# A change to a kernel

A Trainium2 kernel in raw Bass. Each change is traced through the code before it is run; then its result is given, and at the end why.

## The inputs

From the reference program:

~~~python
D_MODEL = 1024
BATCH = 1
SEQ = 256
DEPTH = 1
LRU_WIDTH = 512
LRU_BLOCKS = 8
LRU_BD = LRU_WIDTH // LRU_BLOCKS
LRU_C = 8.0
CONV_W = 4
DIFF_HEADS = 4
DIFF_HD = 64
DIFF_QBLK = 128
SWA_HEADS = 8
SWA_KV_HEADS = 2
SWA_GROUP = SWA_HEADS // SWA_KV_HEADS
SWA_HD = 64
WINDOW = 128
SWA_BLK = WINDOW
N_BRANCHES = 3
BRANCH_WIDTH = 512
REL_BUCKETS = 32
REL_MAX_DIST = 128
N_ATTN_HEADS = DIFF_HEADS + SWA_HEADS
N_EXPERTS = 32
TOP_K = 4
D_FF = 1024
SWIGLU_LIMIT = 7.0
SWIGLU_ALPHA = 1.702
MOE_BLK = 128
NORM_EPS = 1e-6
NEG_INF = -1e30
IN_SPLITS = (LRU_WIDTH, LRU_WIDTH,
             DIFF_HEADS * 2 * DIFF_HD, DIFF_HEADS * 2 * DIFF_HD, DIFF_HEADS * 2 * DIFF_HD,
             SWA_HEADS * SWA_HD, SWA_KV_HEADS * SWA_HD, SWA_KV_HEADS * SWA_HD,
             N_BRANCHES * D_MODEL)
IN_WIDTH = sum(IN_SPLITS)
MEM_LEN = 256
SSM_WIDTH = 512
SSM_GROUP = 16
SSM_GROUPS = SSM_WIDTH // SSM_GROUP
SSM_STATE = 64
DSA_HEADS = 8
DSA_HEAD_DIM = 64
IDX_HEADS = 4
IDX_DIM = 64
def setup_inputs(seed=0):
    out = dict(first_inputs(seed))
    for name, value in second_inputs(seed + 1).items():
        if name != "x":
            out[name + "_2"] = value
    return out
def setup_inputs(seed=0):
    import zlib
    import numpy as np
    out = dict(_drawn_inputs(seed))
    spreads = {}
    factors = {'norm_mix': 3.009,
     'lru_ba': 8.0,
     'lru_bx': 8.0,
     'diff_qnorm': 3.5,
     'diff_knorm': 8.0,
     'diff_subln': 3.221,
     'swa_qnorm': 6.079,
     'swa_knorm': 4.982,
     'swa_sinks': 5.72,
     'b1': 4.225,
     'b2': 5.015,
     'g_mem_2': 8.0,
     'lam_re_2': 200.0,
     'c_re_2': 175.616,
     'g_q_2': 30.292,
     'g_k_2': 28.281,
     'g_qm_2': 8.0,
     'g_km_2': 8.0,
     'b_expert_2': 34.092,
     'lam_im_2': 64.0,
     'log_dt_2': 64.0,
     'b_re_2': 64.0,
     'b_im_2': 64.0,
     'c_im_2': 64.0,
     'w_glu_2': 4.536,
     'g_ffn_2': 6.79,
     'b_group_2': 8.0}
    for name, (base, spread) in spreads.items():
        noise = np.random.default_rng([zlib.crc32(name.encode()), seed]).standard_normal(out[name].shape)
        drawn = base * np.exp(spread * noise) if base else spread * noise
        out[name] = jnp.asarray(drawn.astype(out[name].dtype))
    for name, factor in factors.items():
        out[name] = (out[name] * factor).astype(out[name].dtype)
    return out
~~~

## The kernel

This version passes the check below. Parts that the changes do not touch are left out, as marked.

~~~python
# ... lines 1 to 3 stand in the diff
import concourse.bass as bass
from concourse import mybir
ALU = mybir.AluOpType
ACT = mybir.ActivationFunctionType
F32 = mybir.dt.float32
I32 = mybir.dt.int32
AX = mybir.AxisListType.X
NSLOT = 10
RING = 8
# ... lines 13 to 47 left out
    def wait_ge(self, sem, value):
        if self.met.get(id(sem), 0) < value:
            self.e.wait_ge(sem, value)
            self.met[id(sem)] = value
# ... lines 52 to 59 left out
    def mark(self):
        return (self.sem, self.n)
def bc(ap, axis, shape):
    return ap.unsqueeze(axis).to_broadcast(shape)
# ... lines 64 to 74 left out
def build(nc, a, out, ctx):
    sem = lambda name: ctx.enter_context(nc.semaphore(name))
    s_pe, s_act, s_dve, s_pool = (sem(n) for n in ("s_pe", "s_act", "s_dve", "s_pool"))
    s_w = [sem(f"s_w{i}") for i in range(NSLOT)]
    s_x, s_c, s_c2, s_cv, s_vr, s_b, s_gb, s_g, s_wa = (
        sem(n) for n in ("s_x", "s_c", "s_c2", "s_cv", "s_vr", "s_b", "s_gb", "s_g", "s_wa"))
# ... lines 81 to 88 left out
    small = ctx.enter_context(nc.sbuf_tensor("small", [128, 108], F32))
    psum = ctx.enter_context(nc.psum_tensor("ps", [128, 4096], F32))
    banks = [psum[:, 512 * i:512 * i + 512] for i in range(8)]
    gd = nc.dram_tensor("bias_rows", (12, 384), F32).ap()
    pe, act, dve, pool, got, wts, slot, bank = (Marks(0) for _ in range(8))
    read = Marks((s_pe, 0))
    px, py, psp, pr = Marks(0), Marks(0), Marks(0), Marks(0)
    tables = (pe, act, dve, pool, got, wts, slot, bank, read, px, py, psp, pr)
    def A(off, *shape, part=None):
        n = int(np.prod(shape))
        return cut(ar[:, off:off + n] if part is None else ar[part[0]:part[1], off:off + n], shape)
    def RG_(i, off, *shape):
        n = int(np.prod(shape))
        if i >= RING:
            return A(MORE[i - RING] + off, *shape)
        return cut(ring[:, i * SLOT + off:i * SLOT + off + n], shape)
    def ps(*name):
        return banks[bank[name if len(name) > 1 else name[0]]]
# ... lines 107 to 109 left out
    X, XN, HT, Y, GMo, GFo, KMTo, VMo, CST, VCo, COL = (
        10832, 12880, 14928, 16976, 19024, 20048, 21072, 22096, 23120, 23760, 23888)
    MORE = (GMo, 6736)
    XV, XNV, YV = A(X, 2, 1024), A(XN, 2, 1024), A(Y, 2, 1024)
    HV = A(HT, 8, 256)
    GM, GF = A(GMo, 1024), A(GFo, 1024)
    KMT, VM = A(KMTo, 4, 256), A(VMo, 2, 512)
    ident, j8, ones, iota, upper = (A(CST + 128 * i, 128) for i in range(5))
    VC = A(VCo, 128)
# ... lines 119 to 126 left out
    b_router, sinks, nsink, mod = cols(32), cols(8), cols(8), cols(2, 16)
    A1, A2, cc, sp, spt, halfb = cols(8), cols(8), cols(8), cols(4), cols(4), cols(8)
    lam, g8, ssx, rx = cols(4), cols(1), cols(2), cols(2)
    ssm_, rm = cols(2), cols(2)
    POS = cols(2)
    cg = cols(16)
    craw, gmem = cg[:, 0:8], cg[:, 8:16]
    st_ = [small[:, 16 * i:16 * i + 16] for i in range(2)]
    nrm = small[:, 32:92]
# ... lines 136 to 138 left out
    vecs = [("b_ada0", r8(a["b_ada"][0, 0:2048]), 16),
# ... lines 140 to 143 left out
            ("lam", r8(a["lru_lambda"][0]), 4), ("g_mix", r8(a["g_mix_2"][0]), 8),
            ("g_ffn", r8(a["g_ffn_2"][0]), 8),
            ("d_skip", r8(a["d_skip_2"][0]), 4), ("subln", r8(a["diff_subln"][0]), 1),
            ("g_qm", r8(a["g_qm_2"][0]), 1), ("g_km", r8(a["g_km_2"][0]), 1),
# ... lines 148 to 152 left out
    NROW = row_at[0]
    vcol = lambda name, i=0, n=1: VC[:, rows[name] + i:rows[name] + i + n]
    VR = A(0, 128)
    OH, MK, GS, REL = A(128, 384, part=(0, 32)), A(512, 384, part=(0, 12)), A(896, 384, part=(0, 12)), A(
        1280, 12, part=(0, 32))
    LAMV, LJ = A(1296, 4, 64), A(1552, 2, 64)
# ... lines 159 to 165 left out
    B2, CT = A(HT, 1024, part=(32, 64)), A(HT + 1024, 256, part=(32, 64))
    MRG = [A(GMo + 128 * i, 128) for i in range(2)]
    DQ, DK, DV, SQ = (RG_(4, 1024 * i, 2, 512) for i in range(4))
# ... lines 169 to 181 stand in the diff
    HGR, ATB = A(2048, 8, 64), A(2560, 8, 128)
    ACB, YG_ = A(3584, 4, 256), A(4608, 4, 512)
    SB = A(6656, 1024).rearrange("p (e i b s) -> p e i b s", e=4, i=2, b=2)
# ... lines 185 to 208 left out
    LB = [RG_(3, 512 * i, 4, 128) for i in range(2)]
    LC = [RG_(3, 1024 + 512 * i, 4, 128) for i in range(2)]
    BD = [RG_(3, 2048 + 512 * i, 16, 2, 16) for i in range(2)]
    CR, CI = RG_(3, 3072, 4, 128), RG_(3, 3584, 4, 128)
    U, RT, QM = RG_(6, 0, 4, 256), RG_(6, 1024, 2, 896), RG_(6, 2816, 2, 512)
    S5S = ((ring, 3 * SLOT + 2048, 6 * SLOT + 1024), (ar, XN, Y))
    W5 = [[cut(m[:, o:o + 1024], (4, 256)) for o in (o0, o0 + 1024, o1, o1 + 1024)] for m, o0, o1 in S5S]
    YG, SGT = W5[0][2], W5[0][3]
    TC = RG_(6, 3072, 4, 256)
# ... lines 218 to 228 left out
    w_in, w_in2 = kpn(a["w_in"][0]), kpn(a["w_in_2"][0])
    w_ada = kpn(a["w_ada"][0])
# ... lines 231 to 236 stand in the diff
        held, turn, count = [None] * NSLOT, {}, [0] * NSLOT
        def fetch(name, src, *shape, lane):
            k = turn.get(lane, 0)
            turn[lane] = k + 1
            i = lane[k % len(lane)]
            if held[i] is not None:
                q.wait_ge(done, pe[("free",) + held[i]])
                if held[i][0] in ("w1", "w2"):
                    q.wait_ge(s_px, px[("free",) + held[i]])
                    q.wait_ge(s_py, py[("free",) + held[i]])
            q.e.dma_start(RG_(i, 0, *shape), src).then_inc(sems[i], 16)
            count[i] += 16
            held[i] = tag + name
            slot[tag + name], wts[tag + name] = i, count[i]
        def rest(name, src, *shape):
            q.e.dma_start(RG_(held.index(tag + name), SLOT // 2, *shape), src).then_inc(s_rest, 16)
        return fetch, rest
    def sync(q):
        fetch, rest = fetcher(q, s_w, s_pe)
        d1 = (0, 1, 2, 3)
        def ada(p, h):
            fetch(("ada", p, h), w_ada[:, :, 1024 * p + 512 * h:1024 * p + 512 * h + 512], 8, 512, lane=d1)
        def gate(c):
            fetch(("gate", 1, c), w_in[:, :, 3328 + 512 * c:3840 + 512 * c], 8, 512, lane=d1)
# ... lines 261 to 269 stand in the diff
        for name, c0, n in (("xr", 0, 512), ("gr", 512, 512), ("dq", 1024, 512), ("dk", 1536, 512),
                            ("dv", 2048, 512), ("sq", 2560, 512), ("skv", 3072, 256)):
            fetch((name,), w_in[:, :, c0:c0 + n], 8, n, lane=d1)
# ... lines 273 to 281 left out
        ada(4, 1)
        for h in range(2):
# ... lines 284 to 300 stand in the diff
            fetch((name,), w_in2[:, :, c0:c0 + n], 8, n, lane=d2)
        q.wait_ge(s_dve, dve["x2", 1])
# ... lines 303 to 306 left out
        got["lam"] = 48
        q.e.dma_start(BR, a["b_re_2"][0].rearrange("(j q) p h -> (q p) j h", q=2)).then_inc(s_bb, 16)
        q.e.dma_start(BI, a["b_im_2"][0].rearrange("(j q) p h -> (q p) j h", q=2)).then_inc(s_bb, 16)
        fetch(("u",), w_in2[:, :, 0:512], 8, 512, lane=d2)
# ... lines 311 to 319 left out
        got["bc"] = k
        def up(n, h, lane):
            w = (a["w_up_ssm_2"], a["w_up_dsa_2"], a["w_up_mem_2"])[n][0]
            fetch(("up", n, h), kpn(w)[:, :, HALF(h)], 4, 512, lane=lane)
        def out2(h, lane):
            fetch(("wo", 2, h), kpn(a["w_out_2"][0])[:, :, HALF(h)], 8, 512, lane=lane)
        for c in range(6):
            fetch(("gate", 2, c), w_in2[:, :, 1988 + 512 * c:2500 + 512 * c], 8, 512, lane=d2)
# ... lines 328 to 361 left out
        for h, tb in ((0, 0), (0, 1), (1, 0), (1, 1)):
            q.wait_ge(s_dve, dve["sum", 2, NE // 4 - 1, 0, tb, h])
            q.e.dma_start(out[0, 128 * tb:128 * tb + 128, HALF(h)], XV[:, tb, HALF(h)]).then_inc(s_out, 16)
        q.wait_ge(s_out, 64)
    class Tensor:
        def __init__(self, t, sems, tag=()):
            self.t, self.sems, self.tag, self.held, self.turn = t, sems, tag, {}, {}
        def claim(self, *name, lane=ALL):
            name = name if len(name) > 1 else name[0]
            k = self.turn.get(lane, 0)
            self.turn[lane] = k + 1
            i = lane[k % len(lane)]
            if i in self.held:
                self.t.wait_ge(*read[self.held[i]])
            self.held[i] = name
            bank[name] = i
            return banks[i]
        def weights(self, *name):
            name = self.tag + name
            self.t.wait_ge(self.sems[slot[name]], wts[name])
            return slot[name]
        def free(self, *name):
            pe[("free",) + self.tag + name] = self.t.n
        def sums(self, o, pairs):
            for i, (l, r) in enumerate(pairs):
                ins = self.t.e.matmul(o, l, r, start=(i == 0), stop=(i == len(pairs) - 1))
            return self.t(ins)
# ... lines 389 to 402 left out
    def tensor_ada(t, w, p, h, lane=ALL):
        W = RG_(w.weights("ada", p, h), 0, 8, 512)
# ... lines 405 to 411 left out
        w.free("ada", p, h)
    def tensor_ada_out(t, w, p, h, lane=ALL):
        b = w.claim("mod", p, h, lane=lane)
        t.wait_ge(s_dve, dve["mr", p, h])
        if p in (2, 5):
            for j in range(4):
                ins = t.e.matmul(b[:, TB(j)], ident[:, 32 * j:32 * j + 1].to_broadcast([128, 128]),
                                 (MR if p == 2 else MRG)[h], start=True, stop=True)
            pe["mod", p, h] = t(ins)
        else:
            pe["mod", p, h] = t(t.e.transpose(b[:, 0:128], MR[h], ident))
    def tensor_start(t, w):
        e = t.e
        t.wait_ge(s_c, 16)
# ... lines 426 to 455 stand in the diff
        for k in ks:
            b = w.claim(name, k)
            for tb in range(2):
                ins = t.e.transpose(b[:, TB(tb)], (XNV if src is None else src)[:, tb, TB(k)], ident)
            pe[name, k] = t(ins)
    def tensor_turned(t, w, name, tb, src):
        t.wait_ge(s_dve, dve["scaled", name, tb])
        for g in range(2):
            b = w.claim(name, tb, g)
            for i in range(4):
                ins = t.e.transpose(b[:, TB(i)], src[:, tb, TB(4 * g + i)], ident)
            pe[name, tb, g] = t(ins)
    def proj_f(t, w, name):
        W = RG_(w.weights(name), 0, 8, 512)
        for f in range(4):
            b = w.claim(name, f)
            pe[name, f] = w.sums(b[:, 0:256], [(W[:, k, TB(f)], HV[:, k, :]) for k in range(8)])
        w.free(name)
    def proj_r(t, w, name, n, after=None):
        W = RG_(w.weights(name), 0, 8, n)
        for tb in range(2):
# ... lines 477 to 479 left out
            pe[name, tb] = w.sums(b[:, 0:n], [(HV[:, k, TB(tb)], W[:, k, :]) for k in range(8)])
        w.free(name)
    def gate_half(t, w, blk, i):
        c, tb, half = i // 4, i // 2 % 2, i % 2
        if half == 0:
            w.claim("gate", blk, c, tb, lane=FILL)
        W = RG_(w.weights("gate", blk, c), 0, 8, 512)
# ... lines 487 to 489 left out
        if half == 1:
            pe["gate", blk, c, tb] = t(ins)
            if tb == 1:
                w.free("gate", blk, c)
    def turned(t, w, name, src, n):
        for c in range(n):
            b = w.claim(name, c, lane=REST)
            for tb in range(2):
                ins = t.e.transpose(b[:, TB(tb)], src[:, tb, TB(c)], ident)
            pe[name, c] = t(ins)
    def turn_p(t, w, blk, u, maps, kc):
        t.wait_ge(s_dve, dve["p", blk, u])
        b = w.claim("pt", blk, u, lane=(6,))
        for n, (i, c) in enumerate([(i, c) for i in maps for c in range(kc)]):
            ins = t.e.transpose(b[:, TB(n)], P[u % 2][:, i, TB(c)], ident)
        pe["pt", blk, u] = t(ins)
    def tensor_dense1(t, w):
        e = t.e
        t.wait_ge(s_dve, dve["xn"])
        tensor_features(t, w, "h1", ks=range(4))
        tensor_ada_out(t, w, 1, 1)
# ... lines 511 to 522 stand in the diff
        t.wait_ge(s_wa, got["wa"])
        for c in range(4):
            t.wait_ge(s_dve, dve["xc", c])
            for i, W in enumerate((WA, WX)):
                b = w.claim("lru", c, i)
                pe["lru", c, i] = w.sums(b[:, 0:256], [(W[:, c, :], XC[:, c, :])])
        proj_r(t, w, "dv", 512)
        proj_r(t, w, "sq", 512)
# ... lines 531 to 596 left out
    def tensor_out(t, w, blk):
# ... lines 598 to 602 left out
        t.wait_ge(s_act, act["mt", blk])
        W = [RG_(w.weights("wo", blk, h), 0, 8, 512) for h in range(2)]
        for tb in range(2):
# ... lines 606 to 614 left out
    TL1, TL2, HL, YL = (4, 5, 6), (3, 4, 5), (0, 1, 2), (6, 7)
# ... lines 616 to 641 left out
    def tensor_route(t, w, m, W, n, cap):
        b = w.claim("rt", m)
        t.wait_ge((s_rt, s_r2)[m - 1], got["rt", m])
# ... lines 645 to 670 left out
    def turned_picks(t, b, u, passes):
        for i, n in enumerate(passes):
            for tb in range(2):
                ins = t.e.transpose(b[:, TB(2 * i + tb)], SWB[:, n, tb, :, :].rearrange("p d s -> p (d s)"), ident)
        return ins
    def gather_pair(t, w, b, p, h, ks):
        e = 2 * p % 4
        for k in ks:
            n = w.sums(b[:, TB(k)], [(XNV[:, tb, TB(4 * h + k)], SB[:, e:e + 2, 0, tb, :]) for tb in range(2)])
        return n
    def gather_weights(t, w, u, lane):
        b = w.claim("swt", 2, u, lane=lane)
        t.wait_ge(s_dve, dve["sel", 2, u])
        for tb in range(2):
            ins = t.e.transpose(b[:, TB(tb)], SWB2[:, 0, tb, :], ident)
        pe["swt", 2, u] = t(ins)
    def gather_rows(t, w, u, lane):
        t.wait_ge(s_dve, dve["pick", 2, u])
        t.wait_ge(s_act, act["rows", 2])
        for h in range(2):
            b = w.claim("hg", 2, u, h, lane=lane)
            for k in range(4):
                pe["hg", 2, u, h, k] = w.sums(b[:, TB(k)], [(XNV[:, tb, TB(4 * h + k)], SB2[u % 2][:, tb, :])
# ... lines 694 to 697 left out
    def spread(t, w, u, lane):
        t.wait_ge(s_act, act["yg", 2, u, 0])
        for tb in range(2):
# ... lines 701 to 706 stand in the diff
        t.wait_ge(s_dve, dve["pick", 1, 1])
        t.wait_ge(s_act, act["rows", 1])
# ... lines 709 to 759 left out
        for u in range(NE):
# ... lines 761 to 876 left out
            px["l2", u] = x.n
            py["l2", u] = y.n
# ... lines 879 to 884 stand in the diff
        for tb in range(2):
            tensor_turned(t, w, "h3", tb, XNV)
        t.wait_ge(s_ssm, got["lam"])
        b = w.claim("lr")
        e.transpose(b[:, 0:16], lr, ident[0:16, 0:16])
        pe["lr"] = t(e.transpose(b[:, 16:32], li, ident[0:16, 0:16]))
        proj_r(t, w, "kqi", 452, "h3")
        proj_r(t, w, "q2", 512)
        def index(tb):
            for pr in range(2):
                for i in range(2):
                    r = slice(64 * i, 64 * i + 64)
                    b = w.claim("ix", tb, pr, i, lane=REST)
                    pe["ix", tb, pr, i] = w.sums(b[:, 0:256], [(QIT[r, pr, TB(tb)], KIT[r, :])])
# ... lines 899 to 913 left out
        for i in range(2):
# ... lines 915 to 920 left out
            t.wait_ge(s_bc, got["bc"])
# ... lines 922 to 1006 left out
        W = RG_(w.weights("glu"), 0, 4, 512)
# ... lines 1008 to 1092 left out
    def sync_past1(q):
        p_pe, p_act, p_dve, p_w = past_sems[0]
        with Region(q, 1, None) as r:
            r.e.dma_start(B1P, a["b1"][0]).then_inc(s_pb, 16)
            fetch, _ = fetcher(r, p_w, p_pe, ("past1",))
# ... lines 1098 to 1102 left out
    def sync_past2(q):
        p_pe, p_act, p_dve, p_w = past_sems[1]
        with Region(q, 2, None) as r:
            fetch, _ = fetcher(r, p_w, p_pe, ("past2",))
# ... lines 1107 to 1246 left out
    def mean_root(v, ss, width, name):
        dve["ms", name] = v(v.own.tensor_scalar(ss, ss, 1.0 / width, 1e-6, ALU.mult, ALU.add))
        v.wait_ge(s_act, act["root", name])
    def scaled_rows(v, dst, src, r):
        for tb in range(2):
            n = v(v.own.tensor_scalar(dst[:, tb, :], src[:, tb, :], r[:, tb:tb + 1], None, ALU.mult))
        return n
    def scaled_block(v, name, tb, dst, src):
        ss, r = ssx[:, tb:tb + 1], rx[:, tb:tb + 1]
        v.wait_ge(s_act, act["sq", name, tb])
# ... lines 1257 to 1273 left out
    def features(v, name, dst, A_, B_):
        for k in range(8):
            v.wait_ge(s_pe, pe[name, k])
            b = ps(name, k)[:, 0:256]
            if B_ is None:
                n = v(v.own.tensor_scalar(dst[:, k, :], b, A_[:, k:k + 1], None, ALU.mult))
            else:
                n = v(v.own.tensor_scalar(dst[:, k, :], b, A_[:, k:k + 1], B_[:, k:k + 1], ALU.mult, ALU.add))
            read[name, k] = v.mark()
        dve[name] = n
    def turned_v(v, name, dst, n, gain, after=None):
        for c in range(n):
            v.wait_ge(s_pe, pe[name, c] if after is None else after)
            k = v(v.own.tensor_scalar(dst[:, c, :], ps(name, c)[:, 0:256], gain, None, ALU.mult))
            read[name, c] = v.mark()
        return k
# ... lines 1290 to 1293 left out
    def vector_ada_out(v, p, h):
        v.wait_ge(s_pe, pe["mod", p, h])
        b = ps("mod", p, h)
        if p in (2, 5):
            v.wait_ge(s_gb, 32)
            g = (GM if p == 2 else GF)[:, HALF(h)]
            v(v.own.tensor_tensor(g, b[:, :], g, ALU.add))
        else:
            c = (p % 3) * 8 + 4 * h
            v(v.own.tensor_tensor(mod[:, p // 3, c:c + 4], b[:, 0:128:32],
                                  vcol("b_ada0" if p < 3 else "b_ada3", c, 4), ALU.add))
        read["mod", p, h] = v.mark()
    def vector_scale(v, A_, nm, p):
        v(v.own.scalar_tensor_tensor(out=A_, in0=mod[:, p, 8:16], scalar=1.0, in1=vcol(nm, 0, 8),
                                     op0=ALU.add, op1=ALU.mult))
    def vector_start(v):
        v.wait_ge(s_pe, pe["cg"])
        dve["cg"] = v(v.own.tensor_copy(cg, ps("cg")[:, 0:16]))
        read["cg"] = v.mark()
        v.wait_ge(s_act, act["c"])
# ... lines 1314 to 1350 stand in the diff
        vector_scale(v, A1, "norm_mix", 0)
    def vector_constants(v):
        v(v.own.tensor_scalar(halfb, vcol("ba", 0, 8), 0.5, None, ALU.mult))
        dve["halfb"] = v.n
        v.wait_ge(s_act, act["spt"])
        v(v.own.tensor_scalar(sp, vcol("lam", 0, 4), -1.0, 0.0, ALU.mult, ALU.max))
        v(v.own.tensor_tensor(sp, sp, spt, ALU.add))
        v(v.own.tensor_scalar(sp, sp, -4.0, None, ALU.mult))
        v(v.own.tensor_tensor(lam[:, 2:3], lam[:, 0:1], lam[:, 1:2], ALU.subtract))
        v(v.own.tensor_scalar(lam[:, 3:4], lam[:, 2:3], -1.0, -LAMBDA_INIT, ALU.mult, ALU.add))
        v(v.own.tensor_scalar(g8, vcol("subln"), 1.0 - LAMBDA_INIT, None, ALU.mult))
    def vector_softmax(v, blk, u, nk, scale, sink):
        st = st_[u % 2]
        v.wait_ge(s_pe, pe["s", blk, u])
        if blk == 1:
            n = u % 4
            bias = (bc(R[:, n, 0:nk][:, ::-1], 1, [128, 2, nk]) if u < 8 else
# ... lines 1368 to 1372 left out
            v(v.own.scalar_tensor_tensor(out=biased, in0=pair(1, u)[:, :, 0:nk], scalar=scale, in1=bias,
# ... lines 1374 to 1376 left out
            v(v.own.tensor_reduce(st[:, 0:2], biased, AX, ALU.max))
            scale = 1.0
        else:
            v(v.own.tensor_reduce(st[:, 0:2], pair(blk, u)[:, :, 0:nk], AX, ALU.max))
        if sink is None:
            dve["nb", blk, u] = v(v.own.tensor_scalar(st[:, 2:4], st[:, 0:2], -scale, None, ALU.mult))
        else:
            v(v.own.scalar_tensor_tensor(out=st[:, 2:4], in0=st[:, 0:2], scalar=-scale, in1=nsink[:, sink:sink + 2],
                                         op0=ALU.mult, op1=ALU.min))
            dve["nb", blk, u] = v(v.own.tensor_tensor(st[:, 8:10], sinks[:, sink:sink + 2], st[:, 2:4], ALU.add))
    def vector_weights(v, blk, u, nk, sink):
# ... lines 1388 to 1391 left out
        v(v.own.reciprocal(st[:, 6:8], st[:, 4:6]))
        for i in range(2):
            n = v(v.own.tensor_scalar(p[:, i, 0:nk], p[:, i, 0:nk], st[:, 6 + i:7 + i], None, ALU.mult))
# ... lines 1395 to 1402 stand in the diff
            v(v.own.tensor_scalar(x, XR[:, c, :], vcol("conv_w", 12 + c), vcol("conv_b", c), ALU.mult, ALU.add))
            for tap in range(3):
                d = 3 - tap
                dve_n = v(v.own.scalar_tensor_tensor(out=x[:, d:256], in0=XR[:, c, 0:256 - d],
                                                     scalar=vcol("conv_w", tap * 4 + c), in1=x[:, d:256],
# ... lines 1408 to 1410 left out
        v(v.own.scalar_tensor_tensor(out=XR, in0=XR, scalar=1.0, in1=bc(sp, 2, [128, 4, 256]),
                                     op0=ALU.add, op1=ALU.mult))
        dve["rg"] = v.n
        v(v.own.scalar_tensor_tensor(out=XC, in0=IG, scalar=1.0, in1=XC, op0=ALU.add, op1=ALU.mult))
        v.wait_ge(s_act, act["aa"])
        v(v.own.tensor_tensor(IG, AA, AA, ALU.mult))
        dve["mult"] = v(v.own.scalar_tensor_tensor(out=XR, in0=IG, scalar=1.0, in1=XR, op0=ALU.add, op1=ALU.mult))
        junk = A(Y, 32, 64)
        v.wait_ge(s_act, act["dk"])
        v(v.own.tensor_tensor(junk, DQK, DQK, ALU.mult))
        v(v.own.tensor_reduce(nrm[:, 0:32], junk, AX, ALU.add))
# ... lines 1422 to 1425 left out
        v(v.own.tensor_reduce(nrm[:, 32:48], junk[:, 0:16, :], AX, ALU.add))
        v(v.own.tensor_tensor(junk[:, 0:4, :], sk3, sk3, ALU.mult))
        v(v.own.tensor_reduce(nrm[:, 48:52], junk[:, 0:4, :], AX, ALU.add))
# ... lines 1429 to 1486 left out
        o3, j3 = (z.rearrange("p b (h w) -> p (b h) w", w=128) for z in (OTK, RG_(5, 2048, 2, 512)))
# ... lines 1488 to 1500 left out
        for tb in range(2):
# ... lines 1502 to 1531 left out
        v(v.own.scalar_tensor_tensor(out=RK, in0=rk, scalar=1.0, in1=SEL[m - 1], op0=ALU.add, op1=ALU.mult))
# ... lines 1533 to 1581 left out
    def vector_spread(v, u):
        order = [(tb, h) for tb in range(2) for h in range(2)]
        if u == NE // 4 - 1:
            order = [(tb, h) for h in range(2) for tb in range(2)]
        for tb, h in order:
            v.wait_ge(s_pe, pe["sp", 2, u, 0, tb, h])
            o = XV[:, tb, HALF(h)]
            dve["sum", 2, u, 0, tb, h] = v(v.own.tensor_tensor(o, ps("sp", 2, u, 0, tb, h)[:, :], o, ALU.add))
            read["sp", 2, u, 0, tb, h] = v.mark()
    def vector_quarters(v, u):
        v.wait_ge(s_pe, pe["sp", 1, u])
        v.wait_ge(s_ps, psp[u])
        for tb in range(2):
            for h in range(2):
                o, b = YV[:, tb, HALF(h)], ps("sp", 1, u, 2 * tb + h)[:, :]
                if u == 0:
                    v(v.own.tensor_copy(o, b))
# ... lines 1599 to 1604 stand in the diff
        v(v.own.memset(E, LOW))
        v.wait_ge(s_pe, pe["rt", 1, 1])
        v.wait_ge(s_b, got["b"])
        b = ps("rt", 1)[:, 0:128].rearrange("p (b n) -> p b n", b=2)[:, :, 0:32]
        v(v.own.tensor_tensor(E[:, :, 0:32], b, bc(b_router, 1, [128, 2, 32]), ALU.add))
        read["rt", 1] = v.mark()
        for tb in range(2):
# ... lines 1612 to 1614 left out
        for tb in range(2):
# ... lines 1616 to 1619 left out
        v(v.own.tensor_reduce(SM, CMB, AX, ALU.add))
        v(v.own.reciprocal(SM, SM))
        dve["cmb", 1] = v(v.own.tensor_tensor(CMB, CMB, bc(SM, 2, [128, 2, 32]), ALU.mult))
# ... lines 1623 to 1636 left out
        for u in range(NE):
# ... lines 1638 to 1644 left out
            for n in range(4):
# ... lines 1646 to 1661 left out
                    v.wait_ge(s_py, py["at", u - 1, 3])
                o = ACB[:, n, :].rearrange("p (r q) -> p q r", r=2)
                dve["ac", u, n] = v(v.own.tensor_tensor(o, lin.rearrange("p (q r) -> p q r", r=2),
# ... lines 1665 to 1670 stand in the diff
        v(v.own.tensor_scalar(k, k, MAGIC, None, ALU.add))
        v(v.own.tensor_scalar(k, k, MAGIC, None, ALU.subtract))
        for cst in (C1, C2, C3):
            v(v.own.scalar_tensor_tensor(out=ang, in0=k, scalar=-cst, in1=ang, op0=ALU.mult, op1=ALU.add))
        return v(v.own.tensor_scalar(ang, ang, 3.1415925, -3.1415925, ALU.min, ALU.max))
    def vector_dense2(v):
        for tb in range(2):
            v(v.own.tensor_tensor(YV[:, tb, :], YV[:, tb, :], GF, ALU.mult))
            dve["x2", tb] = v(v.own.tensor_tensor(XV[:, tb, :], XV[:, tb, :], YV[:, tb, :], ALU.add))
        for tb in range(2):
            scaled_block(v, "h3", tb, XNV, XV)
        for tb in range(2):
            features_block(v, "h3", tb, vcol("g_mix", 0, 8), None)
# ... lines 1684 to 1697 left out
        v.wait_ge(s_pos, got["pos"])
        v(v.own.tensor_copy(PR, PRI.bitcast(I32)))
        own = KD
        v(v.own.tensor_tensor(own, PR.rearrange("p (b q) -> p b q", b=2), bc(ident, 1, [128, 2, 128]), ALU.mult))
        v(v.own.tensor_reduce(POS, own, AX, ALU.add))
        for tb in range(2):
# ... lines 1704 to 1735 left out
        def rotate(h0, n):
            lo, hi = r4[:, :, h0:h0 + n, 0:32], r4[:, :, h0:h0 + n, 32:64]
            w1, w2 = (NJ[:, 896 * i:896 * i + 64 * n].rearrange("p (b h w) -> p b h w", b=2, w=32) for i in range(2))
            cs, sn = (bc(z, 2, [128, 2, n, 32]) for z in (CS, SN))
            v(v.own.tensor_tensor(w1, lo, sn, ALU.mult))
            v(v.own.tensor_tensor(w2, hi, sn, ALU.mult))
            v(v.own.tensor_tensor(lo, lo, cs, ALU.mult))
            v(v.own.tensor_tensor(lo, lo, w2, ALU.subtract))
            v(v.own.tensor_tensor(hi, hi, cs, ALU.mult))
            v(v.own.tensor_tensor(hi, hi, w1, ALU.add))
# ... lines 1746 to 1755 left out
        ss = nrm[:, 16:34]
# ... lines 1757 to 1798 left out
        def turn_in(c):
            m, o0, o1 = S5S[c % 2]
            step = (o1 - o0) // 256
# ... lines 1802 to 1877 left out
        for tb in range(2):
# ... lines 1879 to 1886 left out
    def vector_moe2(v):
# ... lines 1888 to 1891 left out
        v.wait_ge(s_r2, got["rt", 2])
# ... lines 1893 to 1896 left out
        for tb in range(2):
# ... lines 1898 to 1900 left out
        for tb in range(2):
# ... lines 1902 to 1908 left out
        for tb in range(2):
# ... lines 1910 to 1914 left out
        for tb in range(2):
# ... lines 1916 to 1951 left out
    def root(s, ss, name):
        s.wait_ge(s_dve, dve["ms", name])
        act["root", name] = s(s.own.activation(ss, ss, ACT.Sqrt))
    def root_block(s, name, tb, ready, junk):
        s.wait_ge(s_dve, ready)
        act["sq", name, tb] = s(s.own.activation(junk[:, tb, :], XV[:, tb, :], ACT.Square,
                                                 accum_out=ssx[:, tb:tb + 1]))
        root(s, ssx[:, tb:tb + 1], (name, tb))
    def squares(s, name, src, junk, ss):
        for tb in range(2):
            n = s(s.own.activation(junk[:, tb, :], src[:, tb, :], ACT.Square, accum_out=ss[:, tb:tb + 1]))
        act["sq", name] = n
    def scalar_start(s):
        e = s.e
        e.dma_start(CGR[0:8, :], r8(a["c"][0])).then_inc(s_cv, 16)
# ... lines 1967 to 1978 stand in the diff
            for o in range(0, 128, width):
# ... lines 1980 to 1985 stand in the diff
        few = [(REL, a["rel_bias"]), (OH, a["consts"][0:32, 384:768]), (MK, a["consts"][0:12, 768:1152]),
               (b_router, a["b_router"][0:1, :].partition_broadcast(128)),
               (LAMV, a["diff_lambda"][0:1].partition_broadcast(128)),
               (sinks, a["swa_sinks"][0:1, :].partition_broadcast(128))]
        for dst, src in few:
            e.dma_start(dst, src).then_inc(s_b, 16)
        got["b"] = 16 * len(few)
        s.wait_ge(s_pool, pool["wax"])
        k = 0
        for W, nm in ((WA, "lru_wa"), (WX, "lru_wx")):
            for hf in range(2):
                r = slice(64 * hf, 64 * hf + 64)
# ... lines 1998 to 2011 stand in the diff
        s.wait_ge(s_dve, dve["lam"])
        s(s.own.activation(lam[:, 0:2], lam[:, 0:2], ACT.Exp))
        act["spt"] = s(s.own.activation(spt, spt, ACT.Ln, bias=1.0))
        e.dma_start(gd, GS).then_inc(s_g, 16)
# ... lines 2016 to 2018 left out
        got["rt", 1] = 16
# ... lines 2020 to 2022 left out
    def scalar_rows(s, name, dst, n=512):
        for tb in range(2):
            s.wait_ge(s_pe, pe[name, tb])
            k = s(s.own.activation(dst[:, tb, :], ps(name, tb)[:, 0:n], ACT.Copy))
            read[name, tb] = s.mark()
        act[name] = k
    def scalar_gate(s, blk, g):
        c, tb = g // 2, g % 2
        s.wait_ge(s_pe, pe["gate", blk, c, tb])
        n = s(s.own.activation(GATE[c][:, tb, :], ps("gate", blk, c, tb)[:, :], ACT.Tanh, scale=0.5))
# ... lines 2033 to 2035 left out
    def scalar_exps(s, blk, u, nk, scale, sink):
# ... lines 2037 to 2054 left out
    def scalar_mt(s, blk):
        for k in range(8):
            s.wait_ge(s_pe, pe[f"mt{blk}", k])
# ... lines 2058 to 2060 left out
    def scalar_dense1(s):
        for name, dst in (("xr", XR), ("gr", GRT)):
# ... lines 2063 to 2081 left out
        for tb in range(2):
# ... lines 2083 to 2104 left out
        for tb in range(2):
            root_block(s, "h2", tb, dve["x1", tb, 1], YV)
        k = 16
        for dst, src in ((GQ, a["g_q_2"][0:1, :].partition_broadcast(128)),
                         (GK, a["g_k_2"][0:1, :].partition_broadcast(128)), (INV, a["consts"][:, 1408:1440])):
            s.e.dma_start(dst, src).then_inc(s_pos, 16)
# ... lines 2111 to 2143 left out
    def scalar_gather_pair(s, p, h):
# ... lines 2145 to 2148 left out
        act["hg", 1, p, h] = s(s.own.activation(HGB[p % 2][:, 4 * h:4 * h + 4, :],
                                                ps("hg", 1, p, h).rearrange("p (k s) -> p k s", k=4), ACT.Copy))
        read["hg", 1, p, h] = s.mark()
    def scalar_rest(s, u):
# ... lines 2153 to 2156 left out
        act["rest", u] = s(s.own.activation(HGR, ps("hr", u).rearrange("p (k s) -> p k s", k=8), ACT.Copy))
        read["hr", u] = s.mark()
    def scalar_gather_weights(s, u):
# ... lines 2160 to 2162 left out
        s(s.own.activation(SWT2[u % 2][:, 0:1, :], ps("swt", 2, u)[:, 0:256].rearrange("p (i q) -> p i q", i=1),
                           ACT.Copy))
        read["swt", 2, u] = s.mark()
    def scalar_gather(s, u, l1):
        scalar_gather_weights(s, u)
        for h in range(2):
            s.wait_ge(s_pe, pe["hg", 2, u, h, 3])
            if u > 1:
                s.wait_ge(s_pe, l1(u - 2))
            n = s(s.own.activation(HGB[u % 2][:, 4 * h:4 * h + 4, :],
# ... lines 2173 to 2178 stand in the diff
        for tb in range(2):
            n = s(s.own.activation(CMB[:, tb, :], E[:, tb, 0:32], ACT.Exp, bias=NM[:, tb:tb + 1]))
        act["cmb", 1] = n
# ... lines 2182 to 2187 left out
        def sigmoid(u, n):
            glu, _, sg = TM[n % 2]
            s.wait_ge(s_dve, dve["glu", u, n])
            act["sg", u, n] = s(s.own.activation(sg, glu, ACT.Sigmoid, scale=1.702))
        def evict(u, n):
# ... lines 2193 to 2199 left out
            act["yg", 1, u, n] = s(s.own.activation(YG_[:, n, :], ps("l2", u, n)[:, :], ACT.Copy))
            read["l2", u, n] = s.mark()
        for u in range(NE):
# ... lines 2203 to 2220 left out
            evict(u, 1)
            turned_act(s, u, 3, (3,))
# ... lines 2223 to 2228 stand in the diff
            s.wait_ge(s_pe, pe["at", u, k])
        elif k == 2:
# ... lines 2231 to 2237 left out
        for i, n in enumerate(passes):
            o = ATB.rearrange("p (s r) n -> p r s n", s=4)[:, :, :, 32 * n:32 * n + 32]
            m = s(s.own.activation(o, ps("at", u, k)[:, 256 * i:256 * i + 256].rearrange(
                "p (r s n) -> p r s n", r=2, s=4), ACT.Copy))
        read["at", u, k] = s.mark()
        act["at", u, k] = m
    def scalar_dense2(s):
        e = s.e
        for tb in range(2):
# ... lines 2247 to 2259 left out
        for tb in range(2):
# ... lines 2261 to 2268 left out
        def turn(name, dst, n):
            for c in range(n):
                s.wait_ge(s_pe, pe[name, c])
                o = dst if n == 1 else dst[:, c, :]
                k = s(s.own.activation(o, ps(name, c)[:, 0:256], ACT.Copy))
                read[name, c] = s.mark()
            return k
# ... lines 2276 to 2352 left out
        for tb in range(2):
# ... lines 2354 to 2356 left out
        for tb in range(2):
# ... lines 2358 to 2361 left out
        for tb in range(2):
# ... lines 2363 to 2390 left out
    def gpsimd(g):
# ... lines 2392 to 2400 left out
        while n < 256:
# ... lines 2402 to 2408 left out
            step = min(16, 512 // n)
# ... lines 2410 to 2482 left out
~~~

## The check

Each version is built for the chip and then run in the instruction-level simulator with its race detector on. The run must end, and the outputs must be finite and agree with the reference within bounds. A version can fail by a data race, a semaphore race, a deadlock, NaN or inf, wrong values, a read of memory that it has not written, or a refusal by the build. The simulator fills memory that was never written with NaN and refuses most reads of bytes that still belong to an earlier tile.

## Change 1, to the kernel above

~~~diff
--- before.py
+++ after.py
@@ -1,3 +1,4 @@
+import collections
 import math
 from contextlib import ExitStack
 import numpy as np
@@ -169,13 +170,15 @@
     DQK = RG_(4, 0, 32, 64)
     SQT, SK2, KT2, OTK = RG_(4, 0, 4, 256), RG_(4, 1024, 2, 256), RG_(4, 1536, 2, 256), RG_(4, 3072, 2, 512)
     XR, XC, IG, AA = (RG_(5, 1024 * i, 4, 256) for i in range(4))
-    KM, KMJ = RG_(5, 2048, 2, 512), RG_(5, 3072, 2, 512)
     R, GRT = RG_(6, 0, 12, 256), RG_(6, 3072, 4, 256)
     QT, KT = A(XN, 4, 256), A(XN + 1024, 4, 256)
     P = [A(Y + 512 * i, 2, 256) for i in range(2)]
     PT = [A(Y + 1024 + 512 * i, 4, 128) for i in range(2)]
     MG, MT = A(Y, 2, 1024), A(XN, 8, 256)
-    MEMT = A(Y, 8, 256)
+    memory_rows = lambda: RG_(slot["mem",], 0, 2, 1024)
+    memory_junk = lambda: RG_(slot["mem",], 2048, 2, 1024)
+    memory_features = lambda: RG_(slot["mem",], 2048, 8, 256)
+    memory_keys = lambda: [RG_(slot["mem",], 1024 * i, 2, 512) for i in range(2)]
     OTMP = [A(2048 + 512 * i, 512) for i in range(2)]
     XS = A(0, 2, 1024)
     HGB = [A(1024 * i, 8, 128) for i in range(2)]
@@ -231,6 +234,7 @@
     wkv = kpn(a["w_mem_kv_2"][0])
     LATE = {1: (2, 1), 5: (3, 0), 9: (3, 1)}
     LATE_BIAS = 14
+    MEMORY = 21
     HALF = lambda h: slice(512 * h, 512 * h + 512)
     TB = lambda tb: slice(128 * tb, 128 * tb + 128)
     def fetcher(q, sems, done, tag=()):
@@ -261,9 +265,6 @@
         def branch(n):
             for h in range(2):
                 fetch(("br", n, h), kpn(a["w_branch"][0, n])[:, :, HALF(h)], 4, 512, lane=d1)
-        fetch(("mem",), a["mem_2"][0].rearrange("(b p) d -> p b d", p=128), 2, 1024, lane=d1)
-        for h in range(2):
-            fetch(("kv", h), wkv[:, :, HALF(h)], 8, 512, lane=d1)
         for p in range(2):
             for h in range(2):
                 ada(p, h)
@@ -284,17 +285,28 @@
             fetch(("wo", 1, h), kpn(a["w_out"][0])[:, :, HALF(h)], 8, 512, lane=d1)
         ada(5, 0)
         ada(5, 1)
-        m1 = (7, 4, 5, 6, 0, 1, 2, 3)
+        order = collections.deque((7, 4, 5, 6, 0, 1, 2, 3))
+        def turn():
+            order.rotate(-1)
+            return (order[-1],)
         q.wait_ge(s_pe, pe["br", 1, 1, 1])
         q.wait_ge(s_dve, dve["od"])
         for u in range(NE):
             w1, w2 = a["w1"][0, u], a["w2"][0, u]
             for c in range(4):
                 fetch(("w1", u, c), w1[256 * c:256 * c + 256, :].rearrange("(p r) n -> p r n", r=2), 2, 2048,
-                      lane=m1)
+                      lane=turn())
             for g in range(2):
                 fetch(("w2", u, g), w2[512 * g:512 * g + 512, :].rearrange("(s p r) n -> p s r n", s=2, r=2),
-                      2, 2, 1024, lane=m1)
+                      2, 2, 1024, lane=turn())
+            if u == MEMORY:
+                memory = order.popleft()
+                fetch(("mem",), a["mem_2"][0].rearrange("(b p) d -> p b d", p=128), 2, 1024, lane=(memory,))
+            if u in (MEMORY + 2, MEMORY + 3):
+                h = u - MEMORY - 2
+                fetch(("kv", h), wkv[:, :, HALF(h)], 8, 512, lane=turn())
+            if u == MEMORY + 4:
+                order.append(memory)
         sync_past1(q)
         d2 = (0, 1, 2)
         for name, c0, n in (("kqi", 1024, 452), ("q2", 512, 512), ("qm", 1476, 512)):
@@ -426,30 +438,13 @@
         t.wait_ge(s_cv, 32)
         b = w.claim("cg")
         pe["cg"] = t(e.transpose(b[:, 0:16], CGR, ident[0:16, 0:16]))
-        MX = RG_(w.weights("mem"), 0, 2, 1024)
-        t.wait_ge(s_dve, dve["mn"])
-        for k in range(8):
-            b = w.claim("mt", k)
-            for tb in range(2):
-                ins = e.transpose(b[:, TB(tb)], MX[:, tb, TB(k)], ident)
-            pe["mt", k] = t(ins)
-        w.free("mem")
-        t.wait_ge(s_dve, dve["mt"])
-        for h in range(2):
-            W = RG_(w.weights("kv", h), 0, 8, 512)
-            for tb in range(2):
-                b = w.claim("kv", h, tb)
-                pe["kv", h, tb] = w.sums(b[:, :], [(MEMT[:, k, TB(tb)], W[:, k, :]) for k in range(8)])
-            w.free("kv", h)
-        t.wait_ge(s_vr, got["vr"])
-        b = w.claim("vc")
-        pe["vc"] = t(e.transpose(b[:, 0:NROW], VR[0:NROW, :], ident[0:NROW, 0:NROW]))
-        t.wait_ge(s_b, got["b"])
-        b = w.claim("gs")
-        pe["gs"] = w.sums(b[0:12, 0:384], [(REL, OH)])
         chunks = [(p, h) for p in range(2) for h in range(2)]
         for n, (p, h) in enumerate(chunks):
             tensor_ada(t, w, p, h)
+            if n == 0:
+                t.wait_ge(s_vr, got["vr"])
+                b = w.claim("vc")
+                pe["vc"] = t(e.transpose(b[:, 0:NROW], VR[0:NROW, :], ident[0:NROW, 0:NROW]))
             if n:
                 tensor_ada_out(t, w, *chunks[n - 1])
     def tensor_features(t, w, name, src=None, ks=range(8)):
@@ -511,12 +506,9 @@
         tensor_features(t, w, "h1", ks=range(4, 8))
         t.wait_ge(s_dve, dve["h1"])
         proj_f(t, w, "xr")
-        t.wait_ge(s_dve, dve["km"])
-        for c in range(4):
-            b = w.claim("kmt", c)
-            for tb in range(2):
-                ins = e.transpose(b[:, TB(tb)], KM[:, tb, TB(c)], ident)
-            pe["kmt", c] = t(ins)
+        t.wait_ge(s_b, got["b"])
+        b = w.claim("gs")
+        pe["gs"] = w.sums(b[0:12, 0:384], [(REL, OH)])
         proj_f(t, w, "gr")
         proj_r(t, w, "dq", 512)
         proj_r(t, w, "dk", 512)
@@ -701,6 +693,30 @@
             for h in range(2):
                 b = w.claim("sp", 2, u, 0, tb, h, lane=lane)
                 pe["sp", 2, u, 0, tb, h] = w.sums(b[:, :], [(SWT2[u % 2][:, 0, TB(tb)], YG2[:, HALF(h)])])
+    def tensor_memory(t, w, step):
+        if step == 1:
+            t.wait_ge(s_dve, dve["mn"])
+            for k in range(8):
+                b = w.claim("mt", k, lane=TL1)
+                for tb in range(2):
+                    ins = t.e.transpose(b[:, TB(tb)], memory_rows()[:, tb, TB(k)], ident)
+                pe["mt", k] = t(ins)
+        if step in (2, 3):
+            h = step - 2
+            t.wait_ge(s_dve, dve["mt"])
+            W = RG_(w.weights("kv", h), 0, 8, 512)
+            for tb in range(2):
+                b = w.claim("kv", h, tb, lane=TL1)
+                pe["kv", h, tb] = w.sums(b[:, :], [(memory_features()[:, k, TB(tb)], W[:, k, :]) for k in range(8)])
+            w.free("kv", h)
+        if step == 4:
+            t.wait_ge(s_dve, dve["km"])
+            for c in range(4):
+                b = w.claim("kmt", c, lane=TL1)
+                for tb in range(2):
+                    ins = t.e.transpose(b[:, TB(tb)], memory_keys()[0][:, tb, TB(c)], ident)
+                pe["kmt", c] = t(ins)
+            w.free("mem")
     def tensor_moe1(t, w):
         e = t.e
         tensor_route(t, w, 1, WR1, 32, 128)
@@ -879,6 +895,7 @@
             for g in range(2):
                 w.free("w2", u, g)
                 px["free", "w2", u, g], py["free", "w2", u, g] = x.n, y.n
+            tensor_memory(t, w, u - MEMORY)
         spread1(NE - 1, counts[NE - 1])
     def tensor_dense2(t, w):
         e = t.e
@@ -1314,37 +1331,17 @@
         v(v.own.scalar_tensor_tensor(out=cc, in0=cc, scalar=1.0, in1=craw, op0=ALU.add, op1=ALU.mult))
         v(v.own.tensor_scalar(cc, cc, 0.5, None, ALU.mult))
         dve["cb"] = v(v.own.tensor_copy(CB, bc(cc, 2, [128, 8, 32])))
-        MX = RG_(slot["mem",], 0, 2, 1024)
-        v.wait_ge(s_act, act["sq", "mem"])
-        mean_root(v, ssm_, 1024.0, "mem")
-        v(v.own.reciprocal(rm, ssm_))
-        dve["mn"] = scaled_rows(v, MX, MX, rm)
-        features(v, "mt", MEMT, gmem, None)
         v.wait_ge(s_act, act["sq", "x"])
         mean_root(v, ssx, 1024.0, "x")
         v(v.own.reciprocal(rx, ssx))
         dve["xn"] = scaled_rows(v, XNV, XV, rx)
-        v.wait_ge(s_act, act["kv"])
-        k3, j3 = (z.rearrange("p b (h w) -> p (b h) w", w=128) for z in (KM, KMJ))
-        ss = nrm[:, 0:8]
-        v(v.own.tensor_tensor(j3, k3, k3, ALU.mult))
-        v(v.own.tensor_reduce(ss, j3, AX, ALU.add))
-        mean_root(v, ss, 128.0, "km")
-        v(v.own.reciprocal(ss, ss))
-        dve["km"] = v(v.own.tensor_tensor(k3, k3, bc(ss, 2, [128, 8, 128]), ALU.mult))
-        v.wait_ge(s_pe, pe["vc"])
-        dve["vc"] = v(v.own.tensor_copy(VC[:, 0:NROW], ps("vc")[:, 0:NROW]))
-        read["vc"] = v.mark()
-        v.wait_ge(s_b, got["b"])
-        v.wait_ge(s_pe, pe["gs"])
-        dve["gs"] = v(v.own.tensor_tensor(GS, ps("gs")[0:12, 0:384], MK, ALU.add))
-        read["gs"] = v.mark()
-        v(v.own.tensor_scalar(nsink, sinks, -1.0, None, ALU.mult))
-        v(v.own.tensor_tensor(LJ, LAMV[:, 0:4:2, :], LAMV[:, 1:4:2, :], ALU.mult))
-        dve["lam"] = v(v.own.tensor_reduce(lam[:, 0:2], LJ, AX, ALU.add))
         chunks = [(p, h) for p in range(2) for h in range(2)]
         for n, (p, h) in enumerate(chunks):
             vector_ada(v, p, h)
+            if n == 0:
+                v.wait_ge(s_pe, pe["vc"])
+                dve["vc"] = v(v.own.tensor_copy(VC[:, 0:NROW], ps("vc")[:, 0:NROW]))
+                read["vc"] = v.mark()
             if n:
                 vector_ada_out(v, *chunks[n - 1])
         vector_ada_out(v, *chunks[-1])
@@ -1395,8 +1392,14 @@
         dve["p", blk, u] = n
     def vector_dense1(v):
         features(v, "h1", HV, A1, mod[:, 0, 0:8])
+        v.wait_ge(s_b, got["b"])
+        v.wait_ge(s_pe, pe["gs"])
+        dve["gs"] = v(v.own.tensor_tensor(GS, ps("gs")[0:12, 0:384], MK, ALU.add))
+        read["gs"] = v.mark()
+        v(v.own.tensor_scalar(nsink, sinks, -1.0, None, ALU.mult))
+        v(v.own.tensor_tensor(LJ, LAMV[:, 0:4:2, :], LAMV[:, 1:4:2, :], ALU.mult))
+        dve["lam"] = v(v.own.tensor_reduce(lam[:, 0:2], LJ, AX, ALU.add))
         vector_constants(v)
-        turned_v(v, "kmt", KMT, 4, vcol("g_km"))
         for c in range(4):
             v.wait_ge(s_act, act["xr", c])
             x = XC[:, c, :]
@@ -1599,6 +1602,25 @@
                 else:
                     v(v.own.tensor_tensor(o, b, o, ALU.add))
                 read["sp", 1, u, 2 * tb + h] = v.mark()
+    def vector_memory(v, step):
+        if step == 0:
+            v.wait_ge(s_act, act["sq", "mem"])
+            mean_root(v, ssm_, 1024.0, "mem")
+            v(v.own.reciprocal(rm, ssm_))
+            dve["mn"] = scaled_rows(v, memory_rows(), memory_rows(), rm)
+        if step == 1:
+            features(v, "mt", memory_features(), gmem, None)
+        if step == 2:
+            v.wait_ge(s_act, act["kv"])
+            k3, j3 = (z.rearrange("p b (h w) -> p (b h) w", w=128) for z in memory_keys())
+            ss = nrm[:, 0:8]
+            v(v.own.tensor_tensor(j3, k3, k3, ALU.mult))
+            v(v.own.tensor_reduce(ss, j3, AX, ALU.add))
+            mean_root(v, ss, 128.0, "km")
+            v(v.own.reciprocal(ss, ss))
+            dve["km"] = v(v.own.tensor_tensor(k3, k3, bc(ss, 2, [128, 8, 128]), ALU.mult))
+        if step == 4:
+            turned_v(v, "kmt", KMT, 4, vcol("g_km"))
     def vector_moe1(v):
         features_block(v, "h2", 1, A2, mod[:, 1, 0:8])
         vector_ada(v, 5, 0)
@@ -1665,6 +1687,7 @@
                                                         sg.rearrange("p (q r) -> p q r", r=2), ALU.mult))
                 if n == 0 and u == LATE_BIAS:
                     biases()
+            vector_memory(v, u - MEMORY)
         vector_quarters(v, NE - 1)
     def vector_angles(v, ang, k):
         v(v.own.tensor_scalar(k, ang, 1.0 / TWO_PI, None, ALU.mult))
@@ -1967,12 +1990,6 @@
         e.dma_start(CGR[8:16, :], r8(a["g_mem_2"][0])).then_inc(s_cv, 16)
         e.dma_start(A(CST, 384), a["consts"][:, 0:384]).then_inc(s_c, 16)
         e.dma_start(XV, a["x"][0].rearrange("(b p) d -> p b d", p=128)).then_inc(s_x, 16)
-        s.wait_ge(s_dve, dve["cg"])
-        act["c"] = s(s.own.activation(cc, craw, ACT.Tanh, scale=0.5))
-        MX = RG_(slot["mem",], 0, 2, 1024)
-        s.wait_ge(s_w[slot["mem",]], wts["mem",])
-        squares(s, "mem", MX, YV, ssm_)
-        root(s, ssm_, "mem")
         k = 0
         for name, src, n in vecs:
             width = 64 if name in ("dqn", "dkn", "sqn", "skn") else 128
@@ -1980,6 +1997,8 @@
                 e.dma_start(VR[rows[name]:rows[name] + n, o:o + width], src).then_inc(s_vr, 16)
                 k += 16
         got["vr"] = k
+        s.wait_ge(s_dve, dve["cg"])
+        act["c"] = s(s.own.activation(cc, craw, ACT.Tanh, scale=0.5))
         s.wait_ge(s_x, 16)
         squares(s, "x", XV, XNV, ssx)
         root(s, ssx, "x")
@@ -1998,14 +2017,6 @@
                 e.dma_start(W[r, :, r], a[nm][0].rearrange("(c h) i j -> h i c j", h=2)[hf]).then_inc(s_wa, 16)
                 k += 16
         got["wa"] = k
-        for h, dst in ((0, KM), (1, VM)):
-            for tb in range(2):
-                s.wait_ge(s_pe, pe["kv", h, tb])
-                n = s(s.own.activation(dst[:, tb, :], ps("kv", h, tb)[:, :], ACT.Copy))
-                read["kv", h, tb] = s.mark()
-            if h == 0:
-                act["kv"] = n
-                root(s, nrm[:, 0:8], "km")
         s.wait_ge(s_dve, dve["vc"])
         s(s.own.activation(spt, vcol("lam", 0, 4), ACT.Abs))
         s(s.own.activation(spt, spt, ACT.Exp, scale=-1.0))
@@ -2173,6 +2184,20 @@
                                    ps("hg", 2, u, h)[:, :].rearrange("p (k s) -> p k s", k=4), ACT.Copy))
             read["hg", 2, u, h] = s.mark()
         act["hg", 2, u] = n
+    def scalar_memory(s, step):
+        if step == 0:
+            s.wait_ge(s_w[slot["mem",]], wts["mem",])
+            squares(s, "mem", memory_rows(), memory_junk(), ssm_)
+            root(s, ssm_, "mem")
+        if step in (2, 3):
+            h = step - 2
+            for tb in range(2):
+                s.wait_ge(s_pe, pe["kv", h, tb])
+                n = s(s.own.activation((memory_keys()[0], VM)[h][:, tb, :], ps("kv", h, tb)[:, :], ACT.Copy))
+                read["kv", h, tb] = s.mark()
+            if h == 0:
+                act["kv"] = n
+                root(s, nrm[:, 0:8], "km")
     def scalar_moe1(s):
         scalar_rows1(s, 0)
         s.wait_ge(s_dve, dve["nm", 1])
@@ -2223,6 +2248,7 @@
             scalar_turned(s, u, 3)
             for n in (2, 3):
                 evict(u, n)
+            scalar_memory(s, u - MEMORY)
         s.e.dma_start(PRI.bitcast(I32), a["positions_2"][0:1, :].partition_broadcast(128)).then_inc(s_pos, 16)
     def turned_act(s, u, k, passes):
         if k < 2:
~~~

### Trace

1. Hunks in order.
 - `collections` is imported.
 - `KM, KMJ, MEMT` go. Lambdas address ring slot `slot["mem",]`: rows at 0, junk and features at 2048, two key buffers at 0 and 1024.
 - `MEMORY = 21`.
 - `sync`: early mem/kv fetches go. `m1` becomes a deque, with mem fetched at u=21, kv at u=23 and 24, and the slot returned at u=25.
 - `tensor_start`: memory work goes and `vc` follows the first ada. `gs` moves after `xr` in dense1.
 - New `tensor_memory`, on banks `TL1` = (4,5,6).
 - DVE: memory leaves `vector_start`, `vc` follows `vector_ada` 0, `gs`/`nsink`/`lam` move into dense1, and `vector_memory` is new.
 - ACT: vecs DMAs issue before the `cg` wait. Memory work moves to `scalar_memory`.

2. Deque. `turn()` rotates left and returns the last entry, so trips give 7,4,5,6,0,1,2,3, the same as `m1`. Each expert makes 6 fetches. After u=21 there are 132, and 132 mod 8 = 4, so the deque reads (0,1,2,3,7,4,5,6). `popleft` gives slot 0. Its last holder is fetch 124, which is u=20's `w2` g=0. `fetch` waits on its `s_pe`, `s_px` and `s_py` free marks, so the old 4096 floats are dead before the mem DMA.

3. Rotation of seven. u=22 takes 1,2,3,7,4,5. u=23 takes 6,1,2,3,7,4, then kv0 takes 5 (holder w2,22,1). u=24 takes 6,1,2,3,7,4, then kv1 takes 5, held by kv0 and freed by `w.free("kv", h)` at the end of PE's u=23. u=25 takes 6,1,2,3,7,4, then slot 0 is appended. u=26 starts at 5, freed by kv1. u=27 takes 4, then 0, held by `("mem",)`, whose free comes at PE's u=25. Every awaited mark belongs to an earlier PE trip, so the sync queue does not wait on PE work that needs a later fetch. With 32 experts, u=25 is inside the loop.

4. Could slot 0 be overwritten while another engine still uses it? The free mark is PE's only. ACT's junk write precedes `act["sq","mem"]`. DVE's features precede `dve["mt"]`. The DVE key square into buffer 1 precedes `dve["km"]`. PE waits on `dve["km"]` before the kmt transposes, then frees. kv1's reads of the features come earlier in PE order, and the Trainium skill says matmuls complete in program order. The chain covers all users.

5. Inside the slot: rows 0..2048; junk 2048..4096, then features over it (8*256 = 2048). DVE writes features only after `act["sq","mem"]`, reached through step 0. ACT writes keys over the rows after `pe["kv",0,tb]`, which follows the eight row transposes on PE. DVE's junk keys at 1024..2048 come after `act["kv"]`. The order holds, and the sizes fit 4096, the size the `w2` fetch uses.

6. First touch after the DMA. ACT waits `s_w[slot["mem",]]` for `wts["mem",]`. DVE comes after ACT, and PE after `dve["mn"]`. Can a later increment of `s_w[0]` meet ACT's wait? The next DMA on slot 0 waits on `("free","mem")`, which depends on this ACT wait through `mn`. No semaphore race.

7. Handshakes.
 - Step 0 (u=21): ACT squares, DVE `ms`, ACT root, DVE `mn`. Both engines stand at their loop ends and each waits on the other's preceding step.
 - Step 1 (u=22): PE transposes k=0..7 on three banks. k=3 waits on DVE's read of k=0, and DVE is at its own u=22 tail.
 - Step 2 (u=23): PE kv0, ACT copies, DVE `ms` "km", ACT root, DVE `km`.
 - Step 3: kv1, ACT copies to `VM`.
 - Step 4: PE waits `km`, kmt, DVE writes `KMT`.
 The printed order has no cycle.

8. Banks. Might the new claims on 4,5,6 hit a live bank? `claim` waits `read[self.held[i]]`, and `mt`, `kv`, `kmt` all get read marks from `features`, `scalar_memory` and `turned_v`. The remaining risk is a previous holder read only in a later DVE or ACT trip, which would deadlock at the tail. `spread1(NE - 1, ...)` after the PE loop pairs with `vector_quarters(v, NE - 1)` after the DVE loop, so those reads lag no more than their writes. The lanes of the rest are in left-out lines; nothing printed shows such a holder.

9. Persistent operands. `gmem`, `ssm_`, `rm` are own columns, and `vcol("g_km")` lies in `VC`, still read in dense2 as `g_mix`. `nrm[:, 0:8]` is rewritten by DVE before ACT roots it. `KMT` and `VM` were already kept live through moe1 by the earlier version, so their bytes are reserved there. They are now written by u=25, ahead of dense2 on the same engines. The waits of their dense2 readers are left out.

10. The moved `gs` and `lam`. ACT at the end of `scalar_start` waits `dve["lam"]`, which is now behind `pe["gs"]`, which is behind `proj_f(xr)`. `xr`'s banks are read only by ACT in dense1, so is there a cycle? After the eight `h1` claims and `mod`, `xr` takes four of eight banks and `gs` a fifth. Earlier holders (`h1`, `mod`) are read by DVE in `vector_ada_out` and `features`, before DVE's own `gs` wait. No claim needs an `xr` bank back before `gs`, so ACT is released. `vector_constants` waits `act["spt"]` after `lam` is issued; that closes too.

11. `vc`. `vector_ada_out` for chunk 0 comes at n=1, after `dve["vc"]` at n=0. ACT's `spt` waits `dve["vc"]`. PE waits `s_vr` for all vecs DMAs, and those no longer wait on DVE, so there is no deadlock.

12. Could the earlier VR DMAs or the longer-lived OH, REL, LAMV (columns 128..1552) meet another buffer? `VR` is columns 0..128, and no printed write lands in these columns during start. `CGR` and `MR` are placed in left-out lines, so this stays unseen.

13. Legality. Square, Sqrt and Copy activations, fp32 transposes to PSUM and DVE single-PSUM-input forms are moved operations with the same shapes. Matmul width stays at 512 within one bank. In dense1 the `gs` matmul keeps its `got["b"]` wait, and `R`'s source DMA of `GS` stays behind `lam`, which follows `gs` on DVE.

14. Weighing: no fault follows from the printed lines. The riskiest new access is the next weight DMA into slot 0 over the memory keys, closed by `w.free("mem")` after the transposes that wait `dve["km"]`. Residual risk is a hidden overlay near `VR`/`LAMV` or a bank holder read late. The forecast is a pass.

Verdict before the run: it passes the check (chance of passing: 80 in 100).

### Result

The version passed the check. It also gave the right result on a Trainium2 chip.

## Why change 1 passed

A near version deadlocked:

~~~text
DeadlockException: Deadlock detected!
simulate(): machine quiescent with 37 timeline(s) still parked — deadlock:
  Core 0: PE waits for SP, SP waits for PE.
  The program has branches, so an instruction said to be still to come may never run.
  Core 0: PE is stuck at I-11057 (Matmult, kernel.py:787): s_w0 (Sem104) is 416 and must be >= 432. SP I-411 (DMACopy, kernel.py:250) would add 16, but SP is stuck at it; 21 more instructions would add to it.
  Core 0: SP is stuck at I-411 (DMACopy, kernel.py:250): s_pe (Sem100) is 449 and must be >= 490. PE I-11064 (Matmult, kernel.py:787) wou
~~~

From that version to this one:

~~~diff
--- before.py
+++ after.py
@@ -1,2 +1,3 @@
+import collections
 import math
 from contextlib import ExitStack
@@ -285,5 +286,8 @@
         ada(5, 0)
         ada(5, 1)
-        m1 = (7, 4, 5, 6, 0, 1, 2, 3)
+        order = collections.deque((7, 4, 5, 6, 0, 1, 2, 3))
+        def turn():
+            order.rotate(-1)
+            return (order[-1],)
         q.wait_ge(s_pe, pe["br", 1, 1, 1])
         q.wait_ge(s_dve, dve["od"])
@@ -292,13 +296,16 @@
             for c in range(4):
                 fetch(("w1", u, c), w1[256 * c:256 * c + 256, :].rearrange("(p r) n -> p r n", r=2), 2, 2048,
-                      lane=m1)
+                      lane=turn())
             for g in range(2):
                 fetch(("w2", u, g), w2[512 * g:512 * g + 512, :].rearrange("(s p r) n -> p s r n", s=2, r=2),
-                      2, 2, 1024, lane=m1)
+                      2, 2, 1024, lane=turn())
             if u == MEMORY:
-                fetch(("mem",), a["mem_2"][0].rearrange("(b p) d -> p b d", p=128), 2, 1024, lane=m1)
+                memory = order.popleft()
+                fetch(("mem",), a["mem_2"][0].rearrange("(b p) d -> p b d", p=128), 2, 1024, lane=(memory,))
             if u in (MEMORY + 2, MEMORY + 3):
                 h = u - MEMORY - 2
-                fetch(("kv", h), wkv[:, :, HALF(h)], 8, 512, lane=m1)
+                fetch(("kv", h), wkv[:, :, HALF(h)], 8, 512, lane=turn())
+            if u == MEMORY + 4:
+                order.append(memory)
         sync_past1(q)
         d2 = (0, 1, 2)
~~~

The easiest break is the weight ring while `("mem",)` keeps one slot from the fetch after expert 21 until `w.free("mem")` in PE's step 4, expert 25.

In the near version mem, like every weight, used `lane=m1`. Six fetches per expert make mem number 132 (from 0). 132 mod 8 = 4, slot 0. Expert 22 takes 133 to 138, expert 23 starts at 139, and its second `w1`, number 140, falls on slot 0 again. `q.wait_ge(done, pe[("free",) + held[i]])` then waits for a mark PE sets two experts later, while PE needs that very weight for expert 23. The message fits: PE needs `s_w0` at 432, has 416, and the missing 16 is SP I-411, itself stuck on `s_pe` 449 below 490. That 490 is mem's free mark is likely; the message does not name it.

Here `memory = order.popleft()` takes slot 0 out of rotation. The other seven carry the weights and both kv halves, and each reuse lies at least seven fetches back, and one expert's trip makes at most seven (six weights, and a kv half in experts 23 and 24), so it waits on an earlier PE trip. `order.append(memory)` returns slot 0 after expert 25's fetches; its first reuse is expert 27's second `w1`, after the free. The deciding rule comes from the code: a fetch on the in-order SP stream must not wait on a PE mark that needs that fetch or a later one.

The trace in hindsight. Step 3 decided it: it ran the seven-slot rotation by hand and found every awaited free mark in an earlier PE trip. Recounting gives the same slots: `popleft` yields 0, kv0 and kv1 take 5, and expert 27 takes 4 then 0. Step 14 ranked the overwrite of the keys as riskiest; the near run shows that the rotation in step 3 was the place that broke. Steps 8, 9 and 12 rested partly on left-out lines: the other bank holders, the dense2 readers' waits, and the placement of `CGR` and `MR`. The pass settles those doubts for the simulator; the chip run gave the right result.

To carry over. When a buffer in a round-robin weight ring is held across several loop trips, count the fetches until its slot comes round again and check that its free mark precedes, on the consumer, every use that needs that fetch or a later one.
